# A change to a kernel

A Trainium2 kernel in raw Bass. Each change is traced through the code before it is run; then its result is given, and at the end why.

## The inputs

From the reference program:

~~~python
D_MODEL = 2048
BATCH = 1
SEQ = 256
DEPTH = 1
ATTN_WIDTH = D_MODEL // 2
ATTN_HEAD_DIM = 128
N_ATTN_HEADS = ATTN_WIDTH // ATTN_HEAD_DIM
SSM_WIDTH = D_MODEL - ATTN_WIDTH
SSM_HEAD_DIM = 64
N_SSM_HEADS = SSM_WIDTH // SSM_HEAD_DIM
N_SSM_GROUPS = 2
SSM_HEADS_PER_GROUP = N_SSM_HEADS // N_SSM_GROUPS
D_STATE = 128
SSM_CONV = 4
SSM_CHUNK = 256
SSM_CONV_CH = SSM_WIDTH + 2 * N_SSM_GROUPS * D_STATE
MOBA_BLOCK = 256
MOBA_TOPK = 3
MOBA_Q_CHUNK = 32
REL_BUCKETS = 32
REL_MAX_DIST = 128
FFN_DIM = 5632
FFN_CONV = 3
IN_COLS = 3 * ATTN_WIDTH + 2 * SSM_WIDTH + 2 * N_SSM_GROUPS * D_STATE + N_SSM_HEADS
EPS = 1e-6
GRID_W = 64
MEM_LEN = 256
NA_HEADS = 8
NA_HEAD_DIM = 128
NA_WIDTH = NA_HEADS * NA_HEAD_DIM
NA_ROWS_MAX = 8
NA_COLS = 16
MLA_HEADS = 8
MLA_Q_RANK = 512
MLA_KV_RANK = 256
MLA_NOPE_DIM = 128
MLA_ROPE_DIM = 64
MLA_V_DIM = 128
MLA_QK_DIM = MLA_NOPE_DIM + MLA_ROPE_DIM
MLA_WIDTH = MLA_HEADS * MLA_V_DIM
ROPE_THETA = 10000.0
Q_BLOCK = 128
X_HEADS = 4
def setup_inputs(seed=0):
    out = dict(first_inputs(seed))
    for name, value in second_inputs(seed + 1).items():
        if name != "x":
            out[name + "_2"] = value
    return out
def setup_inputs(seed=0):
    import zlib
    import numpy as np
    out = dict(_drawn_inputs(seed))
    spreads = {}
    factors = {'norm_mix_g': 2.761,
     'conv_ssm_b': 8.0,
     'd_skip': 4.111,
     'ssm_norm_g': 3.47,
     'norm_ffn_g': 3.278,
     'conv_ffn_b': 8.0,
     'ln_mix_2': 2.926,
     'q_norm_2': 8.0,
     'kv_norm_2': 4.916,
     'na_out_norm_2': 5.122,
     'mla_out_norm_2': 5.479,
     'ln_mem_2': 8.0,
     'mem_norm_2': 8.0,
     'ln_ffn_2': 5.037,
     'final_norm_2': 2.789}
    for name, (base, spread) in spreads.items():
        noise = np.random.default_rng([zlib.crc32(name.encode()), seed]).standard_normal(out[name].shape)
        drawn = base * np.exp(spread * noise) if base else spread * noise
        out[name] = __import__('jax').numpy.asarray(drawn.astype(out[name].dtype))
    for name, factor in factors.items():
        out[name] = (out[name] * factor).astype(out[name].dtype)
    return out
~~~

## The kernel

This version passes the check below. Parts that the changes do not touch are left out, as marked.

~~~python
from contextlib import ExitStack
import numpy as np
import concourse.bass as bass
from concourse import mybir
F32 = mybir.dt.float32
F32R = mybir.dt.float32r
I32 = mybir.dt.int32
ALU = mybir.AluOpType
ACT = mybir.ActivationFunctionType
AX_X = mybir.AxisListType.X
P = 128
D = 2048
S = 256
# ... lines 14 to 25 left out
REL = 512
GRID = 64
# ... lines 28 to 39 left out
G0, _g = {}, 0
for _name, _n in GROUPS:
    G0[_name] = _g
# ... lines 43 to 46 left out
ADA_AT, ADA_TURN, ADA_LAST, ADA_SEM = [], [], [], []
# ... lines 48 to 89 left out
NORM = {_n: _i + 1 for _i, _n in enumerate(["mem", "mix", "mixs", "moba", "ffn", "lnmix", "qkv", "na", "mla"])}
# ... lines 91 to 115 left out
def block_program(nc, stream, ada, xT, memT, vecs, consts, onehot, relb, rpb_dram, fin_row, out, rel_small,
                  rel_dram, k_dram, v_dram):
    ctx = ExitStack()
    with ctx:
        def sb(name, shape, dt=F32):
            return ctx.enter_context(nc.sbuf_tensor(name, shape, dt))
        def sem(name):
            return ctx.enter_context(nc.semaphore(name))
# ... lines 124 to 129 left out
        arena = sb("arena", [P, 15 * 1024])
        with nc.sbuf_tensor("work", [P, 4096], F32) as work, nc.sbuf_tensor("rstd", [P, 3 * S], F32) as rstd:
# ... lines 132 to 139 left out
        ones = sb("ones", [P, P])
        mod = sb("mod", [P, 6, 16])
        small = sb("small", [P, 64])
# ... lines 143 to 156 left out
        qx_r, kx_r = region(0, 16), region(2, 16)
# ... lines 158 to 168 left out
        ps = ctx.enter_context(nc.psum_tensor("ps", [P, 8, 512], F32))
        tab_row = stage_v[0:8, 0:REL]
        dt_row = stage_v[0:16, REL:REL + S]
        def xtok(t, lo, n):
            half, at = lo // 512, lo % 512
            return stage_v[:, lo:lo + n] if t == 0 else v_r[:, half, 512 + at:512 + at + n]
        scratch = arena[:, 14336:15360]
        row_a, row_b, row_c = rstd[:, 0:S], rstd[:, S:2 * S], rstd[:, 2 * S:3 * S]
# ... lines 177 to 180 left out
        EARLY4 = arena[:, 10240:11264]
        fin_ln = small[:, 48:64]
        fin_sq, fin_v, fin_u, fin_y = small[:, 48:56], small[:, 56:58], small[:, 58:60], small[:, 60:62]
# ... lines 184 to 187 left out
        def tok(i, t):
            return small[:, 40 + 4 * i + t:41 + 4 * i + t]
        tok_v, tok_u = small[:, 16:18], small[:, 18:20]
        TOKENS = {"na": small[:, 20:22], "mla": small[:, 22:24], "lnmem": small[:, 24:26], "lnffn": small[:, 40:42]}
# ... lines 192 to 195 left out
        def quad_turned_at(q):
            return ps[:, 4 + 2 * (q % 2):6 + 2 * (q % 2), :].rearrange("p b (c t) -> p (b c) t", t=S)
        def staging(k):
# ... lines 199 to 204 stand in the diff
            return sq[:, k % 2, 0:n * S].rearrange("p (c t) -> p c t", t=S)
        def tmp_of(k):
            return tmp[:, k % 2, :].rearrange("p (c t) -> p c t", t=S)
# ... lines 208 to 213 left out
        def early(k):
            return arena[:, 10240 + k * S:10240 + (k + 1) * S]
# ... lines 216 to 219 left out
        def stage(g):
            return arena[:, g * 1024:(g + 1) * 1024]
# ... lines 222 to 229 left out
        evac = [sem("evac0"), sem("evac1")]
# ... lines 231 to 234 left out
        fold_ready, dts_ready, zsq_ready = sem("fold_ready"), sem("dts_ready"), sem("zsq_ready")
# ... lines 236 to 242 left out
        reload_done, y_scaled = sem("reload_done"), sem("y_scaled")
# ... lines 244 to 260 left out
        r_ready, r_summed, row_ready = sem("r_ready"), sem("r_summed"), sem("row_ready")
        tok_ps, tok_ready = sem("tok_ps"), sem("tok_ready")
        last_res, last_sq = sem("last_res"), sem("last_sq")
        wa_pair, log_ready, root_ready = sem("wa_pair"), sem("log_ready"), sem("root_ready")
        fs_ready, fh_ready, fl_ready = sem("fs_ready"), sem("fh_ready"), sem("fl_ready")
        xr_ready, mod_scaled = sem("xr_ready"), sem("mod_scaled")
        taps_ready = sem("taps_ready")
# ... lines 268 to 273 stand in the diff
        def const(name, a=0, b=None):
            width = dict(CONST)[name]
# ... lines 276 to 284 left out
        def acc_tok(G):
            return ps[:, 2 * (G % 2):2 * (G % 2) + 2, :]
        def acc_b(c):
            return ps[:, 4 + 2 * c:6 + 2 * c, :].rearrange("p b (c t) -> p (b c) t", t=S)
        def ada_slot(n):
            at = ADA_AT[n] - 15360
            return arena[:, ADA_AT[n]:ADA_AT[n] + 1024] if at < 0 else work[:, 3072 + at:4096 + at]
# ... lines 292 to 305 left out
        def _(sp):
# ... lines 307 to 311 left out
            def ada_row(n):
# ... lines 313 to 320 left out
                if n == ADA_X:
                    sp.wait_ge(r_ready, NORM["mixs"])
# ... lines 323 to 391 left out
        def _(pool):
            pool.memset(ones[:, :], 1.0).then_inc(ones_ready, 1)
# ... lines 394 to 403 left out
        def _(act):
# ... lines 405 to 419 left out
            def group_done(halves):
                act.wait_ge(half_used, halves)
# ... lines 422 to 425 left out
            def square2(k, src, n=4):
                if k >= 2:
                    act.wait_ge(sq2_done, k - 1)
                act.activation(sq2(k, n), src, ACT.Square).then_inc(sq2_ready, 1)
            def res_quad(q):
                return res[:, 4 * q:4 * q + 4, :]
            def operand(name, q, at, free):
# ... lines 433 to 435 left out
                act.copy(a_hi[:, at:at + 4, :], tmp_of(k)).then_inc(ah_ready, 1)
            def load_bias(u, kind, h):
                slot = bias[:, u % 2, :]
                if kind == "moba":
                    for qt in range(2):
                        src = bass.AP(rel_dram.tensor, h * P * REL + S - 1 - P * qt, [[REL - 1, P], [1, seen(u, qt)]])
                        act.dma_start(slot[:, keys(u, qt)], src).then_inc(bias_landed[u % 2], 16)
                else:
                    act.dma_start(slot, rpb_dram[h]).then_inc(bias_landed[u % 2], 16)
            def exp_head(u):
                act.wait_ge(max_ready, u + 1)
                src = logit[:, u % 2, :] if u < 16 else ps[:, 4 + u % 2, :]
                for qt in range(2):
                    ins = act.activation(prob[:, u % 2, keys(u, qt)], src[:, keys(u, qt)],
                                         ACT.Exp, bias=small[:, 4 * (u % 2) + qt:4 * (u % 2) + qt + 1],
                                         scale=1.0 if u < 16 else 192 ** -0.5,
# ... lines 452 to 461 left out
            def head_operand(u, queries, at, gain, free):
# ... lines 463 to 466 left out
                act.activation(a_hi[:, at, :], o, ACT.Copy, scale=gain).then_inc(ah_ready, 1)
# ... lines 468 to 471 left out
            act.activation(small[:, 16:32], col("c", 0, 16), ACT.Silu).then_inc(c_ready, 1)
            memory = region(0, 16)
            def memory_pair(k):
                if k >= 4:
                    act.wait_ge(mem_low, k - 3)
                for j in range(2):
                    c = 2 * k + j
                    act.activation(mem_scaled(k)[:, j, :], memory[:, c, :], ACT.Copy, scale=col("mem_g", c))
                    ins = act.activation(a_hi[:, c, :], memory[:, c, :], ACT.Copy, scale=col("mem_g", c))
# ... lines 481 to 491 left out
            act.dma_start(con[:, :], consts).then_inc(s_const, 16)
            def spill_out(g):
# ... lines 494 to 499 stand in the diff
                t = tmp_of(k)
                for j in range(4):
                    c = 4 * q + j
                    ins = act.activation(t[:, j, :], t[:, j, :], ACT.Identity, bias=mod[:, 1, c:c + 1],
                                         scale=mod[:, 0, c:c + 1])
                ins.then_inc(tmp_ready, 1)
                operand("mix", q, 4 * q, 58 + 2 * q)
            for h in range(2, 64):
# ... lines 508 to 513 left out
                    act.wait_ge(rel_row, 1)
                    act.dma_start(rel_small, tab_row).then_inc(scr_stored, 16)
                if h in (29, 31, 33, 35):
# ... lines 517 to 533 stand in the diff
                    act.wait_ge(mod_scaled, 1)
                    mix_operand(0)
# ... lines 536 to 546 stand in the diff
            spill_out(7)
            for g in range(2):
                spill_out(g)
            hx, hb, hq = H0["xs"], H0["bz"], H0["qkv"]
            def rel_rows(j):
                dst = bass.AP(rel_dram.tensor, 2 * j * P * REL, [[REL, P], [P * REL, 2], [1, REL]])
                src = bass.AP(rel_small.tensor, 2 * j * REL, [[0, P], [REL, 2], [1, REL]])
                act.dma_start(dst, src).then_inc(scr_stored, 16)
            def first_taps(name, g, j, par):
                act.wait_ge(half_used, H0[name] + 8 * g + 8)
                for c in range(4):
                    act.activation(conv[:, par, c, :], acc(G0[name] + g)[:, c, :], ACT.Identity,
                                   scale=col("cs_w", 4 * (4 * j + c) + 3), bias=col("cs_b", 4 * j + c))\
# ... lines 560 to 563 left out
            def conv_silu(G, dst, par):
                act.wait_ge(evac[G % 2], G // 2 + 1)
                act.activation(dst, conv[:, par], ACT.Silu).then_inc(silu_ready, 1)
# ... lines 567 to 594 left out
            def qkv_out(g):
# ... lines 596 to 604 left out
                else:
                    j = g - 4
                    act.copy(v_r[:, :, 512 * j:512 * j + 512], acc_tok(G)).then_inc(evac[G % 2], 1)
# ... lines 608 to 661 left out
            act.wait_ge(r_summed, NORM["mixs"])
            rows2 = rstd[:, 0:2 * S]
            act.activation(rows2, ps[:, 6, :], ACT.Ln, scale=1.0 / 512, bias=small[:, 36:37]).then_inc(log_ready, 1)
            act.wait_ge(log_ready, 1)
            act.activation(rows2, rows2, ACT.Exp, scale=-0.5).then_inc(root_ready, 1)
# ... lines 667 to 702 left out
            act.wait_ge(r_summed, NORM["ffn"])
            act.activation(row_b, ps[:, 4, 0:S], ACT.Ln, scale=1.0 / D, bias=small[:, 36:37]).then_inc(log_ready, 1)
            act.wait_ge(log_ready, 2)
            act.activation(row_a, row_b, ACT.Exp, scale=-0.5).then_inc(root_ready, 1)
# ... lines 707 to 788 left out
            def res_turned(q):
                if q == 0:
                    act.wait_ge(tok_ready, 2)
# ... lines 792 to 833 left out
            def side(i):
# ... lines 835 to 842 left out
                if i in (14, 15):
                    j = i - 14
                    G = G0["ukv"] + 2 + j
                    group_done(H0["ukv"] + 3 + j)
                    if j == 0:
                        act.wait_ge(tok_ready, 3)
                    for t in range(2):
                        ins = act.activation(v2_r[:, t, 512 * j:512 * j + 512], acc_tok(G)[:, t, :], ACT.Copy,
                                             scale=tok(1, t))
# ... lines 852 to 871 left out
            hb2, hx = H0["wb2"], H0["xq"]
            his(hb2 + 5, 2)
# ... lines 874 to 881 stand in the diff
                residual_ready(from_)(q)
                for t in range(2):
# ... lines 884 to 912 left out
            def exp_x(u):
                act.wait_ge(max_ready, u + 1)
                for qt in range(2):
                    ins = act.activation(prob[:, u % 2, qt * S:(qt + 1) * S], ps[:, 4, qt * S:(qt + 1) * S],
                                         ACT.Exp, bias=small[:, 4 * (u % 2) + qt:4 * (u % 2) + qt + 1],
                                         scale=512 ** -0.5,
# ... lines 919 to 923 left out
            def xq_staged(x):
                if x == 0:
                    act.wait_ge(tok_ready, 4)
                stage_out(4 + x, G0["xq"] + x, hx + 8 * x + 8, lambda t: token("lnmem", t))
            def xo_high(q, src):
                act.wait_ge(half_used, hx + 26 + 2 * q)
                act.copy(a_hi[:, 4 * q:4 * q + 4, :], src).then_inc(ah_ready, 1)
# ... lines 931 to 972 left out
            def gate_silu(g, i=None):
                halves = hg + 8 * g + 8
                act.wait_ge(half_used, halves if i is None else i * 16 + halves)
                for t in range(2):
                    ins = act.activation(conv[:, g % 2, t, :], acc_tok(G0["gu"] + g)[:, t, 0:S], ACT.Silu,
                                         scale=tok(0, t))
                ins.then_inc(silu_ready, 1)
            his(hg + 12, 3)
            act.wait_ge(tok_ready, 5)
# ... lines 982 to 1001 left out
            def fin2_square(q, t):
                at = 2048 + q % 2 * 1024 + 512 * t
# ... lines 1004 to 1010 left out
            def fin2_scaled(t):
                act.wait_ge(fin_ready, t + 1)
                for q in range(2):
                    y = res_tok(q)[:, t, :]
                    act.activation(y, y, ACT.Copy, scale=fin_y[:, t:t + 1]).then_inc(out_scaled if q == 0 else out_own, 1)
# ... lines 1016 to 1028 left out
        def _(pe):
# ... lines 1030 to 1033 left out
            def half_T(h, out4, c0, first, last, chunks=4, i=None, step=0):
# ... lines 1035 to 1037 left out
                for k in range(2):
                    for f in range(chunks):
# ... lines 1040 to 1042 left out
                        pe.matmul(o, w_hi[:, h % SLOTS, w], a_lo[:, c0 + k, :], start=False, stop=False,
                                  skip_group_check=True)
# ... lines 1045 to 1130 left out
            def half_of(kind, name, n, per=8, c0=0, al=None):
                g, s = n // per, n % per
                G, h = G0[name] + g, H0[name] + n
                if s == 0:
                    pe.wait_ge(evac[G % 2], G // 2)
                if al is not None and s % 2 == 0:
                    al_quad(al + s // 2 + 1)
                if kind == "T":
                    half_T(h, acc(G), c0 + 2 * s, s == 0, s == per - 1)
                else:
                    half_N(h, acc_tok(G), c0 + 2 * s, s == 0, s == per - 1)
            def ada_sum(s, bank=7, at=0):
                pe.wait_ge(fold_ready, 2 * s + 2)
# ... lines 1144 to 1146 left out
                for r in range(4):
                    mm = pe.matmul(ps[32 * r:32 * r + 32, bank, at:at + 16], const("fold"), blocks[:, r, :],
                                   start=True, stop=True, skip_group_check=True)
                mm.then_inc(ada_summed, 1)
            def row_sums(name, *sums_):
                pe.wait_ge(r_ready, NORM[name])
                for o, parts in sums_:
                    for k, r in enumerate(parts):
                        mm = pe.matmul(o, ones[:, :], r, start=k == 0, stop=k == len(parts) - 1,
                                       skip_group_check=True)
                mm.then_inc(r_summed, 1)
            def token_sums(name, o, part_):
                pe.wait_ge(r_ready, NORM[name])
                for t in range(2):
                    mm = pe.matmul(o[:, t:t + 1], part_[:, t * P:(t + 1) * P], ones[:, 0:1], start=True, stop=True,
                                   skip_group_check=True)
                mm.then_inc(r_summed, 1)
            def transposed(src, o):
                for t in range(2):
# ... lines 1166 to 1172 stand in the diff
                    pe.matmul(ps[0:8, 1, 0:S], tab_rel, tab_hot[:, 0:S],
# ... lines 1174 to 1187 stand in the diff
                if n == 62:
                    ada_sum(1)
# ... lines 1190 to 1196 stand in the diff
            G, h = G0["dt"], H0["dt"]
            pe.wait_ge(evac[G % 2], G // 2)
            wait_half(h)
            wait_half(h + 1)
            o = acc_tok(G)[0:16, 0, 0:S]
            for k in range(16):
                w = slice(k * 16, (k + 1) * 16)
                pe.matmul(o, w_hi[:, h % 4, w], a_hi[:, k, :], start=k == 0, stop=False, skip_group_check=True)
                pe.matmul(o, w_hi[:, h % 4, w], a_lo[:, k, :], start=False, stop=False, skip_group_check=True)
                mm = pe.matmul(o, w_lo[:, h % SLOTS, w], a_hi[:, k, :], start=False, stop=k == 15,
                               skip_group_check=True)
            mm.then_inc(half_used, 2)
            def turn_steps():
                pe.wait_ge(dt_copied, 1)
                for t in range(2):
                    mm = pe.transpose(acc_tok(G0["dt"])[:, 1, 16 * t:16 * t + 16], dt_row[:, t * P:(t + 1) * P],
                                      ident[0:16, 0:16])
                mm.then_inc(dt_turned, 1)
            for n in range(24):
# ... lines 1216 to 1219 left out
                half_of("T", "bz", n)
# ... lines 1221 to 1231 left out
            pe.wait_ge(fold_ready, 7)
# ... lines 1233 to 1241 left out
            for g in range(2):
                pe.matmul(ps[:, 4 + g, 0:S], bc_r[:, g, 0:P], bc_r[:, 2 + g, :], start=True, stop=True,
                          skip_group_check=True)
                pe.matmul(ps[:, 4 + g, S:S + P], bc_r[:, g, P:S], bc_r[:, 2 + g, P:S], start=True,
                          stop=True, skip_group_check=True).then_inc(gram_ready, 1)
            def segment(h):
# ... lines 1248 to 1255 left out
                for k, r in enumerate((seg_hi, seg_lo)):
                    mm = pe.matmul(o[:, P:S], ones_r[:, :], r[:, h % 2, S:S + P], start=False, stop=k == 1,
                                   skip_group_check=True)
# ... lines 1259 to 1285 left out
            def scores(u):
# ... lines 1287 to 1289 left out
                if u == 1:
                    pe.wait_ge(fold_ready, ADA_X // 16)
# ... lines 1292 to 1295 left out
                for qt in range(2):
                    o = ps[:, 4 + u % 2, keys(u, qt)]
                    a = slice(qt * P, (qt + 1) * P)
                    if u < 16:
                        mm = pe.matmul(o, q_r[:, h, a], k_r[:, h, 0:seen(u, qt)], start=True, stop=True,
                                       skip_group_check=True)
                    else:
                        pe.matmul(o, qn_r[:, h, a], kn_r[:, h, :], start=True, stop=False, skip_group_check=True)
                        mm = pe.matmul(o, ckv_r[:, h // 2, a], ckv_r[:, 6 + h % 2, :], start=False, stop=True,
                                       skip_group_check=True)
# ... lines 1306 to 1309 left out
            def turn(u):
# ... lines 1311 to 1314 left out
                if u < 8:
                    for kt, qt in ((0, 0), (0, 1), (1, 1)):
                        at = keys(u, qt).start + kt * P
# ... lines 1318 to 1364 left out
            for p in range(2):
                for s in range(4):
# ... lines 1367 to 1369 left out
                    for k in range(2):
                        for f in range(2 * p, 2 * p + 2):
                            w = slice(k * 512 + f * P, k * 512 + (f + 1) * P)
                            o, c = acc(G)[:, f, :], 2 * s + k
                            pe.matmul(o, w_hi[:, h % SLOTS, w], a_hi[:, c, :], start=c == 0 and f % 2 == 0, stop=False,
                                      skip_group_check=True)
# ... lines 1376 to 1384 left out
            pe.wait_ge(row_ready, 2)
            pe.wait_ge(r_ready, NORM["ffn"])
# ... lines 1387 to 1396 left out
            mm.then_inc(r_summed, 1)
# ... lines 1398 to 1413 left out
            def down(name, hs0):
# ... lines 1415 to 1437 left out
                def last_step(n):
                    pe.wait_ge(hl_ready, hs0 + n + 1)
                    for t in range(2):
                        a = slice(t * P, (t + 1) * P)
                        for s in range(4):
# ... lines 1443 to 1446 left out
                            for k in range(2):
                                w = slice(k * 512, k * 512 + 512)
                                pe.matmul(o, a_hi[:, c0 + k, a], w_hi[:, h % SLOTS, w], start=False, stop=False,
                                          skip_group_check=True)
                                pe.matmul(o, a_lo[:, c0 + k, a], w_hi[:, h % SLOTS, w], start=False, stop=False,
                                          skip_group_check=True)
# ... lines 1453 to 1499 left out
            def rotate(G, chunks):
                pe.wait_ge(evac[G % 2], G // 2)
                for j, c in enumerate(chunks):
                    mm = pe.matmul(acc(G)[:, j, :], const("rot"), ckv_r[:, c, :], start=True, stop=True,
                                   skip_group_check=True)
# ... lines 1505 to 1512 left out
            pe.wait_ge(row_ready, 3)
# ... lines 1514 to 1529 left out
            pe.matmul(ps[:, 5, 0:S], const("rot"), ckv_r[:, 6, :], start=True, stop=True,
                      skip_group_check=True).then_inc(rot_ready, 1)
# ... lines 1532 to 1537 left out
            pe.wait_ge(row_ready, 4)
# ... lines 1539 to 1580 left out
            pe.wait_ge(tok_ready, 3)
            scores(8)
            for u in range(8, 24):
# ... lines 1584 to 1589 left out
                if u == 18:
                    pe.wait_ge(row_ready, 5)
# ... lines 1592 to 1602 left out
            def xq_half(n):
                half_of("N", "xq", n, al=al_before("lnmem") if n < 8 else None)
            def xo_half(n):
# ... lines 1606 to 1609 left out
                if g == 0 and s % 2 == 0:
                    al_quad(al_before("xo") + s // 2 + 1)
                half_N(H0["xo"] + n, acc_tok(G), 2 * s, s == 0, s == 7)
# ... lines 1613 to 1618 stand in the diff
                        mm = pe.matmul(ps[:, 4, qt * S:(qt + 1) * S], qx_r[:, 4 * x + c, qt * P:(qt + 1) * P],
                                       kx_r[:, 4 * x + c, :], start=c == 0, stop=c == 3, skip_group_check=True)
                mm.then_inc(s_ready, 1)
# ... lines 1622 to 1629 left out
            def values_x(u):
# ... lines 1631 to 1636 left out
                for c in range(4):
                    for kt in range(2):
                        w = slice((4 * x + c) * P, (4 * x + c + 1) * P)
                        mm = pe.matmul(x_out()[:, c, :], vx_r[:, kt, w], probT[:, u % 2, kt * S:(kt + 1) * S],
                                       start=kt == 0, stop=kt == 1, skip_group_check=True)
# ... lines 1642 to 1648 stand in the diff
                if n % 8 == 7 and n < 32:
                    turn_x(24 + n // 8)
                if n % 8 == 1 and n > 8:
# ... lines 1652 to 1658 left out
            for n in range(16):
                half_of("N", "gu", n, al=al_before("lnffn") if n < 8 else None)
            groups("N", "gu", 2, 22)
            down("down2", 22)
        @block.vector
        def _(dve):
# ... lines 1665 to 1672 left out
            def ada_narrow(n):
# ... lines 1674 to 1697 left out
                at = 32 * (hs % 2) + 16 * u
# ... lines 1699 to 1703 left out
                else:
                    ins.then_inc(fold_ready, 1)
                    dve.wait_ge(fold_ready, hs + 1)
            def ada_row(n):
# ... lines 1708 to 1711 left out
                if k == 0 and hs >= 2:
                    dve.wait_ge(fold_ready, hs - 1 if n < NARROW else hs)
# ... lines 1714 to 1727 left out
            def fold_half(hs, sums):
                s, p = hs // 2, hs % 2
                at = 13312 if hs >= 10 else 12288 if hs == 8 else 11264
                t = arena[:, at:at + 1024]
                dve.wait_ge(fold_ready, hs) if hs else None
# ... lines 1733 to 1736 left out
                dve.tensor_reduce(folded[:, s % 2, 32 * p:32 * p + 32], t.rearrange("p (b i) -> p b i", i=32), AX_X,
                                  ALU.add).then_inc(fold_ready, 1)
# ... lines 1739 to 1743 left out
            def ada_mod(s, bank=7, at=0):
                dve.wait_ge(ada_summed, s + 1)
                sl = ADA_ORDER[s]
                dve.tensor_tensor(mod[:, s, :], ps[:, bank, at:at + 16], col("b_ada", 16 * sl, 16), ALU.add)\
                   .then_inc(mod_ready, 1)
                dve.wait_ge(mod_ready, s + 1)
                if sl in (1, 4):
                    g = col("mix_g" if sl == 1 else "ffn_g", 0, 16)
                    dve.scalar_tensor_tensor(out=mod[:, s, :], in0=mod[:, s, :], scalar=1.0, in1=g,
                                             op0=ALU.add, op1=ALU.mult).then_inc(mod_scaled, 1)
                    dve.wait_ge(mod_scaled, 1 if sl == 1 else 2)
            def root(v, u, y):
                link(dve.tensor_scalar(u.bitcast(I32), v.bitcast(I32), 1, None, ALU.logical_shift_right))
                settle()
                link(dve.tensor_scalar(y.bitcast(I32), u.bitcast(I32), -1.0, float(0x5F3759DF), ALU.mult,
                                       ALU.add))
                settle()
                for _ in range(3):
                    link(dve.scalar_tensor_tensor(out=u, in0=v, scalar=-0.5, in1=y, op0=ALU.mult,
                                                  op1=ALU.mult))
                    settle()
                    link(dve.tensor_tensor(u, u, y, ALU.mult))
                    settle()
                    link(dve.scalar_tensor_tensor(out=y, in0=u, scalar=1.5, in1=y, op0=ALU.add,
                                                  op1=ALU.mult))
                    settle()
            def means(name, *sums_):
                dve.wait_ge(r_summed, NORM[name])
# ... lines 1772 to 1774 left out
            def add_up(k, dst, n=4):
                dve.wait_ge(sq2_ready, k + 1)
                dve.tensor_reduce(dst, sq2(k, n).rearrange("p c t -> p t c"), AX_X, ALU.add).then_inc(sq2_done, 1)
            def joined(k, first, dst):
                dve.wait_ge(sq2_done, k + 1)
                dve.tensor_reduce(dst, first.rearrange("p (c t) -> p t c", t=S), AX_X, ALU.add).then_inc(r_ready, 1)
            def parts_ready(k):
                dve.wait_ge(sq2_done, k + 1)
                dve.engine_nop().then_inc(r_ready, 1)
            def low(name, q, at, src):
                dve.wait_ge(ah_ready, al_before(name) + q + 1)
                dve.tensor_tensor(a_lo[:, at:at + 4, :], src, a_hi[:, at:at + 4, :].bitcast(F32),
                                  ALU.subtract).then_inc(al_ready, 1)
            def low_of_ring(name, q, at):
                low(name, q, at, tmp_of(tmp_before(name) + q))
            def res_quad(q):
                return res[:, 4 * q:4 * q + 4, :]
            def token_scaled(name, q, n):
                if q >= 2:
# ... lines 1794 to 1801 stand in the diff
                        ins = dve.transpose(y[:, :, :, 32 * a:32 * a + 32], x[:, :, :, 32 * b:32 * b + 32])
                return ins
            def stage_turned(k, G, dst):
                dve.wait_ge(evac[G % 2], G // 2 + 1)
                turned(staging(k), dst).then_inc(staged_turned, 1)
            def quad_in(name, q):
                if q >= 2:
                    dve.wait_ge(al_ready, al_before(name) + q - 1)
                turned(res_tok(q), quad_turned_at(q)).then_inc(quad_turned, 1)
# ... lines 1811 to 1817 left out
            def out_residual(q, G, halves, name=None):
                dve.wait_ge(half_used, halves)
                for t in range(2):
                    y = res_tok(q)[:, t, :]
                    ins = dve.scalar_tensor_tensor(out=y, in0=acc_tok(G)[:, t, :], scalar=token(name, t) if name else 1.0,
# ... lines 1823 to 1825 left out
            def token_norm(name, n):
# ... lines 1827 to 1833 left out
                dve.engine_nop().then_inc(tok_ready, 1)
            def out_rows(dst, G, row, halves, n=4):
                dve.wait_ge(half_used, halves)
                dve.tensor_tensor(dst, acc(G)[:, 0:n, :], over_chunks(row, n), ALU.mult).then_inc(evac[G % 2], 1)
            def tok_copy(at, n, src, width=2):
                dve.wait_ge(tok_ps, n)
                dve.tensor_copy(small[:, at:at + width],
                                ps[:, 7, src:src + width * P].rearrange("p (t n) -> p t n", n=P)[:, :, 0])\
                   .then_inc(tok_ready, 1)
            def front(u):
                dve.wait_ge(s_ready, u + 1)
                src = ps[:, 4 + u % 2, :]
                neg = small[:, 4 * (u % 2):4 * (u % 2) + 2]
                lo = keys(u, 0).start
                if u < 16:
# ... lines 1849 to 1856 left out
                    src = logit[:, u % 2, :]
# ... lines 1858 to 1881 left out
            def heads_sum(n, src, dst):
                dve.wait_ge(hsq_ready, n)
                dve.tensor_reduce(dst, src.rearrange("p c t -> p t c"), AX_X, ALU.add).then_inc(r_ready, 1)
# ... lines 1885 to 1912 left out
            def convolve(dst, src, w, b, taps, signal, extra=None, first=None):
# ... lines 1914 to 1917 left out
                for shift in range(1, taps):
                    if first is None or shift > 1:
                        settle(extra)
                    for c in range(4):
                        if first is not None and shift == 1:
                            dve.wait_ge(tap_ready, first + c // 2 * 2 + 2)
                        ins = dve.scalar_tensor_tensor(out=dst[:, c, shift:S], in0=src[:, c, 0:S - shift],
                                                       scalar=w(c, taps - 1 - shift),
                                                       in1=dst[:, c, shift:S], op0=ALU.mult, op1=ALU.add)
# ... lines 1927 to 1935 left out
            dve.engine_nop().then_inc(evac[G % 2], 1)
            link(dve.memset(tab_row[:, S:REL], MASKED))
            dve.memset(small[:, 36:37], EPS)
# ... lines 1939 to 1946 left out
            add_up(0, early(0))
            add_up(1, early(1))
# ... lines 1949 to 1951 left out
            dve.tensor_copy(tab_row[:, 0:S], ps[0:8, 1, 0:S]).then_inc(rel_row, 1)
            add_up(2, early(2))
# ... lines 1954 to 1974 stand in the diff
                    if q == 3:
                        joined(7, EARLY4, row_b)
                if h == 40:
                    boundary(0)
                if h == 43:
                    means("mix", (ps[:, 6, 0:S], D))
                    root(ps[:, 6, 0:S], ps[:, 6, S:2 * S], row_a)
                if h == 62:
                    boundary(1)
                ada_rows(rows_by(h))
                if h in (45, 48):
                    q = (45, 48).index(h)
# ... lines 1987 to 2004 left out
            dve.tensor_copy(dt_row, acc_tok(G)[0:16, 0, 0:S]).then_inc(dt_copied, 1)
# ... lines 2006 to 2020 left out
            dve.wait_ge(fold_ready, 6)
# ... lines 2022 to 2090 left out
            dve.engine_nop().then_inc(r_ready, 1)
# ... lines 2092 to 2142 left out
            dve.engine_nop().then_inc(row_ready, 1)
# ... lines 2144 to 2172 left out
            dve.engine_nop().then_inc(evac[G % 2], 1)
            dve.wait_ge(r_summed, NORM["ffn"])
            dve.engine_nop().then_inc(sq2_done, 1)
# ... lines 2176 to 2238 left out
            dve.wait_ge(fold_ready, 10)
# ... lines 2240 to 2299 left out
            root(v1, u1, row_c)
            link(dve.scalar_tensor_tensor(out=v2, in0=v2, scalar=1.0 / D, in1=row_c, op0=ALU.mult, op1=ALU.mult))
            settle()
            link(dve.tensor_tensor(v2, v2, row_c, ALU.mult))
            settle()
            link(dve.tensor_scalar(v2, v2, EPS, None, ALU.add))
            settle()
            root(v2, u2, row_b)
            dve.tensor_tensor(row_a, row_b, row_c, ALU.mult).then_inc(row_ready, 1)
# ... lines 2309 to 2315 stand in the diff
            add_up(K0["qkv"] + 1, part(1), n=2)
            parts_ready(21)
            def win2_out(dst, g):
                stage_turned(g - 2, win2_group(g), dst)
# ... lines 2320 to 2337 left out
            def turned_in_banks(n, G, chunks):
# ... lines 2339 to 2345 left out
                dve.engine_nop().then_inc(rot_done, 1)
            turned_key()
            win2_out(q_r[:, 4:8, :], 3)
            means("qkv", (ps[:, 6, 0:S], 512), (ps[:, 6, S:2 * S], 256))
            root(ps[:, 6, :], ps[:, 5, :], rstd[:, S:3 * S])
# ... lines 2351 to 2357 stand in the diff
                for t in range(2):
                    ins = dve.tensor_scalar(dst[:, t, :], acc_tok(G)[:, t, :], tok(i, t), None, ALU.mult)
# ... lines 2360 to 2364 left out
            def side(i):
# ... lines 2366 to 2370 left out
                if i == 9:
                    out_rows(qn_r[:, 0:4, :], G0["uq"] + 1, row_b, hq2 + 4)
                if i == 10:
                    out_rows(qn_r[:, 4:8, :], G0["uq"] + 2, row_b, hq2 + 6)
                if i == 11:
                    turned_in_banks(2, G0["rot"], 4)
                if i == 13:
                    out_rows(kn_r[:, 4:8, :], G0["ukv"] + 1, row_c, hk2 + 2)
                if i in (20, 22, 26, 30):
                    mix_out("wa2", (20, 22, 26, 30).index(i), "na")
# ... lines 2381 to 2386 left out
            for u in range(8, 24):
# ... lines 2388 to 2404 left out
                if u == 17:
                    dve.wait_ge(r_summed, NORM["na"])
                    dve.tensor_scalar(tok_v, ps[:, 6, S:S + 2], 1.0 / 1024, EPS, ALU.mult, ALU.add).then_inc(row_ready, 1)
                    dve.wait_ge(row_ready, 5)
                    root(tok_v, tok_u, TOKENS["na"])
            late_low(23)
            heads_sum(24, qn_r, part(0))
            dve.wait_ge(r_summed, NORM["mla"])
# ... lines 2413 to 2415 left out
            root(v, u, TOKENS["mla"])
# ... lines 2417 to 2422 left out
                    turned_low("lnmem", q - 1)
            turned_low("lnmem", 3)
# ... lines 2425 to 2433 stand in the diff
                    xo_low(2, x_out())
                dve.wait_ge(s_ready, u + 1)
                neg = small[:, 4 * (u % 2):4 * (u % 2) + 2]
                link(dve.tensor_reduce(neg, ps[:, 4, :].rearrange("p (q k) -> p q k", q=2), AX_X, ALU.max,
                                       negate=True))
# ... lines 2439 to 2444 stand in the diff
            ho = H0["xo"]
            def xo_out(q):
# ... lines 2447 to 2461 left out
            def gated(g):
                G, base = G0["gu"] + g, 25 + g + 1
                dve.wait_ge(silu_ready, base)
                dve.tensor_tensor(conv[:, g % 2, 2:4, :], acc_tok(G)[:, :, S:2 * S], conv[:, g % 2, 0:2, :], ALU.mult)                   .then_inc(evac[G % 2], 1)
# ... lines 2466 to 2492 left out
            def last_out(q, t):
                dve.wait_ge(tok_done, 2 * t + q - 1)
                token_residual(q, t, acc_tok(G0["down2"] + q)).then_inc(last_y, 1)
# ... lines 2496 to 2549 left out
    both = np.stack([gate.reshape(k, -1, 256), value.reshape(k, -1, 256)], axis=2)
# ... lines 2551 to 2556 left out
    after = (p[:, None] > p[None, :]).astype(np.float32)
# ... lines 2558 to 2576 left out
def _near(rpb):
# ... lines 2578 to 2582 left out
    row, at = np.broadcast_arrays(7 + r - 2 * qt - q // GRID, np.clip(15 - c + k, 0, 30))
# ... lines 2584 to 2624 left out
    turned = lambda x: x[0].T.reshape(16, P, S).transpose(1, 0, 2)
# ... lines 2626 to 2644 left out
~~~

## The check

Each version is built for the chip and then run in the instruction-level simulator with its race detector on. The run must end, and the outputs must be finite and agree with the reference within bounds. A version can fail by a data race, a semaphore race, a deadlock, NaN or inf, wrong values, a read of memory that it has not written, or a refusal by the build. The simulator fills memory that was never written with NaN and refuses most reads of bytes that still belong to an earlier tile.

## Change 1, to the kernel above

~~~diff
--- before.py
+++ after.py
@@ -199,6 +199,9 @@
             at = k % 2 * 1024
             s = arena[:, 12288 + at:13312 + at] if k < 4 else work[:, at:at + 1024]
             return s.rearrange("p (t n) -> p t n", t=2)
+        def key_stage(g):
+            at = 12288 + g * 1024 if g < 2 else g * 1024
+            return arena[:, at:at + 1024].rearrange("p (t n) -> p t n", t=2)
         def over_chunks(row, n):
             return row.unsqueeze(1).broadcast_to([P, n, S])
         def sq2(k, n=4):
@@ -268,6 +271,7 @@
         fg_ready, hsq_ready = sem("fg_ready"), sem("hsq_ready")
         staged_turned = sem("staged_turned")
         ckv_high, ckv_low = sem("ckv_high"), sem("ckv_low")
+        keys_landed, keys_turned = sem("keys_landed"), sem("keys_turned")
         tsq_ready, quad_turned = sem("tsq_ready"), sem("quad_turned")
         def col(name, i=0, n=1):
             return vec[:, V0[name] + i:V0[name] + i + n]
@@ -494,6 +498,13 @@
                 G = G0["xk"] + g
                 act.wait_ge(evac[G % 2], G // 2 + 1)
                 act.dma_start(k_dram[g] if g < 4 else v_dram[g - 4], stage(g)).then_inc(spill[g], 16)
+            MEMORY_OUT = (10, 18, 26, 34, 42, 50, 57)
+            def memory_out(g):
+                G = G0["xk"] + g
+                st = stage(g).rearrange("p (t n) -> p t n", t=2)
+                for t in range(2):
+                    ins = act.activation(st[:, t, :], acc_tok(G)[:, t, :], ACT.Copy, scale=tok(0, t))
+                ins.then_inc(evac[G % 2], 1)
             def mix_operand(q):
                 k = tmp_before("mix") + q
                 act.wait_ge(xr_ready, q + 1)
@@ -517,17 +528,13 @@
                     q = (29, 31, 33, 35).index(h)
                     act.wait_ge(s_res[q], 16)
                     square2(K0["mix"] + q, res_quad(q))
-                if h in (44, 50, 57):
-                    g = (44, 50, 57).index(h)
-                    group_done(40 + 8 * g)
-                    G = G0["xv"] + g
+                if h in MEMORY_OUT:
+                    g = MEMORY_OUT.index(h)
+                    group_done(8 + 8 * g)
                     if g == 0:
                         act.wait_ge(tok_ready, 1)
-                    st = stage(4 + g).rearrange("p (t n) -> p t n", t=2)
-                    for t in range(2):
-                        ins = act.activation(st[:, t, :], acc_tok(G)[:, t, :], ACT.Copy, scale=tok(0, t))
-                    ins.then_inc(evac[G % 2], 1)
-                    if g == 2:
+                    memory_out(g)
+                    if g == 6:
                         spill_out(6)
                 if h == 61:
                     act.wait_ge(mod_ready, 2)
@@ -536,11 +543,7 @@
                 if h == 62:
                     mix_operand(1)
             group_done(64)
-            G = G0["xv"] + 3
-            st = stage(7).rearrange("p (t n) -> p t n", t=2)
-            for t in range(2):
-                ins = act.activation(st[:, t, :], acc_tok(G)[:, t, :], ACT.Copy, scale=tok(0, t))
-            ins.then_inc(evac[G % 2], 1)
+            memory_out(7)
             mix_operand(2)
             his(67, 1)
             mix_operand(3)
@@ -874,8 +877,8 @@
             act.wait_ge(r_ready, NORM["mla"])
             act.wait_ge(al_ready, al_before("mla") + 8)
             for j in range(4):
-                act.dma_start(kx_r[:, 4 * j:4 * j + 4, :], k_dram[j].rearrange("p (c t) -> p c t", t=S))\
-                   .then_inc(reload_done, 16)
+                act.dma_start(key_stage(j), k_dram[j].rearrange("p (t n) -> p t n", t=2)).then_inc(keys_landed, 16)
+            for j in range(4):
                 act.dma_start(vx_r[:, :, 512 * j:512 * j + 512], v_dram[j].rearrange("p (t n) -> p t n", t=2))\
                    .then_inc(reload_done, 16)
             def squares(name, q, from_):
@@ -1166,7 +1169,6 @@
                     mm = pe.transpose(o[:, t * P:(t + 1) * P], src[:, t * P:(t + 1) * P], ident)
                 mm.then_inc(tok_ps, 1)
             ident = const("ident")
-            early4 = [early(k) for k in range(4)]
             for n in range(64):
                 if n == 2:
                     pe.wait_ge(rel_landed, 32)
@@ -1174,14 +1176,17 @@
                               start=True, stop=True).then_inc(rel_ps, 1)
                 if n == 8:
                     pe.wait_ge(ones_ready, 1)
-                    row_sums("mem", (ps[:, 7, 0:S], early4))
+                    pe.wait_ge(r_ready, NORM["mem"])
+                    for t in range(2):
+                        for k in range(4):
+                            mm = pe.matmul(ps[:, 7, t:t + 1], early(k)[:, t * P:(t + 1) * P], ones[:, 0:1], start=k == 0,
+                                           stop=k == 3, skip_group_check=True)
+                    mm.then_inc(r_summed, 1)
                 if n == 8:
                     pe.wait_ge(rel_row, 1)
                 if n == 40:
                     pe.wait_ge(s_const, 16)
-                    pe.wait_ge(row_ready, 1)
-                    pe.wait_ge(fold_ready, 2)
-                    transposed(row_c, ps[:, 7, S:2 * S])
+                    pe.wait_ge(tok_ready, 1)
                     ada_sum(0)
                 if n == 43:
                     row_sums("mix", (ps[:, 6, 0:S], [row_b]))
@@ -1190,7 +1195,7 @@
                 if n < 8:
                     pe.wait_ge(mem_low, n + 1)
                 if n < 32:
-                    half_of("T", "xk", n)
+                    half_of("N", "xk", n)
                 else:
                     half_of("N", "xv", n - 32)
             groups("T", "xs", 0, 2, al=al_before("mix"))
@@ -1613,6 +1618,7 @@
             def scores_x(u):
                 x = u - 24
                 pe.wait_ge(staged_turned, 5 + x)
+                pe.wait_ge(keys_turned, 2 * x + 2)
                 pe.wait_ge(exp_done, u)
                 for qt in range(2):
                     for c in range(4):
@@ -1642,7 +1648,7 @@
                 mm.then_inc(o_ready, 1)
             for n in range(8):
                 xq_half(n)
-            pe.wait_ge(reload_done, 128)
+            pe.wait_ge(reload_done, 64)
             for n in range(40):
                 if n % 8 == 4 and n < 32:
                     scores_x(24 + n // 8)
@@ -1794,8 +1800,8 @@
                     dve.wait_ge(al_ready, al_before(name) + q - 1)
                 dve.tensor_tensor(tmp_of(tmp_before(name) + q), res_quad(q), over_chunks(row_a, 4), ALU.mult)\
                    .then_inc(xr_ready, 1)
-            def turned(src, dst):
-                for a in range(4):
+            def turned(src, dst, rows=range(4)):
+                for a in rows:
                     for b in range(4):
                         x = src[32 * a:32 * a + 32].rearrange("p t (c n) -> p c t n", c=4)
                         y = dst[32 * b:32 * b + 32].rearrange("p c (t n) -> p c t n", t=2)
@@ -1954,21 +1960,13 @@
             add_up(3, early(3))
             parts_ready(3)
             ada_rows(4)
-            v, u = ps[:, 7, 0:S], ps[:, 7, S:2 * S]
+            v, u = ps[:, 7, 0:2], ps[:, 7, 2:4]
             means("mem", (v, D))
-            root(v, u, row_c)
+            root(v, u, small[:, 40:42])
             dve.engine_nop().then_inc(row_ready, 1)
-            def boundary(s):
-                ada_mod(s)
-                if s == 0:
-                    tok_copy(40, 1, S)
-                    dve.wait_ge(tok_ready, 1)
+            dve.engine_nop().then_inc(tok_ready, 1)
+            boundary = ada_mod
             for h in range(7, 64):
-                if h % 8 == 0 and h <= 32:
-                    g = h // 8 - 1
-                    G = G0["xk"] + g
-                    st = stage(g).rearrange("p (c t) -> p c t", t=S)
-                    out_rows(st, G, row_c, h)
                 if h in (30, 32, 34, 36):
                     q = (h - 30) // 2
                     add_up(K0["mix"] + q, early(q))
@@ -2309,7 +2307,7 @@
             dve.wait_ge(row_ready, 3)
             hw2 = H0["win2"]
             out_rows(ckv_r[:, 0:4, :], win2_group(0), row_a, hw2 + 8)
-            tok_copy(40, 3, 0, 4)
+            tok_copy(40, 1, 0, 4)
             out_rows(ckv_r[:, 4:7, :], win2_group(1), row_a, hw2 + 16, 3)
             dve.wait_ge(tok_ready, 2)
             add_up(K0["qkv"], part(0))
@@ -2351,7 +2349,7 @@
             dve.engine_nop().then_inc(row_ready, 1)
             win2_out(k_r[:, 0:4, :], 4)
             win2_out(k_r[:, 4:8, :], 5)
-            tok_copy(44, 4, S)
+            tok_copy(44, 3, S)
             dve.wait_ge(tok_ready, 3)
             def out_tok(dst, G, i, halves):
                 dve.wait_ge(half_used, halves)
@@ -2425,9 +2423,17 @@
             token_norm("lnmem", 8)
             def xo_low(q, src):
                 low("xo", q, 4 * q, src)
+            def keys_half(g, part_):
+                if g == 0 and part_ == 0:
+                    dve.wait_ge(keys_landed, 64)
+                turned(key_stage(g), kx_r[:, 4 * g:4 * g + 4, :], rows=(2 * part_, 2 * part_ + 1)).then_inc(keys_turned, 1)
+            keys_half(0, 0)
+            keys_half(0, 1)
             for x in range(4):
                 u = 24 + x
                 stage_turned(u - 20, G0["xq"] + x, qx_r[:, 4 * x:4 * x + 4, :])
+                if x < 3:
+                    keys_half(x + 1, 0)
                 if x == 2:
                     xo_low(0, qx_r[:, 0:4, :])
                 if x == 3:
@@ -2439,6 +2445,8 @@
                 settle()
                 dve.tensor_scalar(neg, neg, 512 ** -0.5, None, ALU.mult).then_inc(max_ready, 1)
                 back(u)
+                if x < 3:
+                    keys_half(x + 1, 1)
                 if x == 2:
                     xo_low(1, qx_r[:, 4:8, :])
             xo_low(3, x_out())
~~~

### Trace

1. The diff, in order:
- `key_stage(g)`: arena 12288, 13312, 2048, 3072, 1024 floats each. Two new semaphores, `keys_landed` and `keys_turned`.
- ACT: `memory_out(g)` at h = 10, 18, 26, 34, 42, 50, 57, plus 7 after the loop. It scales `acc_tok` by `tok(0, t)` into `stage(g)` and increments `evac`.
- ACT reload: four k loads to `key_stage`, four v loads to `vx_r`, counted apart.
- PE: the "mem" sums become columns 0 and 1 of bank 7. At n = 40 `transposed(row_c, ...)` goes. `xk` becomes kind "N". `scores_x` waits on `keys_turned`. `reload_done` goes from 128 to 64.
- DVE: `turned` takes `rows`. The "mem" root is two columns into `small[:, 40:42]`, followed by `tok_ready`. The `out_rows` for xk go. `tok_copy` counts go from 3 to 1 and from 4 to 3. `keys_half` is added.

2. Mem sums. For t = 0, k runs 0..3 with `start` at k = 0 and `stop` at 3, then t = 1 follows. The second start clears bank 7's written bits but not column 0's data, and column 0 receives no further matmul (the Trainium skill's PSUM page: bits are cleared, not data). `o` is [128,1], from `early(k)[:, 128 columns]` as stationary and `ones[:, 0:1]` as moving; the shapes fit. `r_ready` >= 1 and `ones_ready` precede it. `r_summed` rises once, as before.

3. Root on two columns. `v = ps[:, 7, 0:2]`, `u = ps[:, 7, 2:4]`, y in SBUF. Each two-input op has one PSUM input and one SBUF input: v with y, u with y. Outputs are 4-byte. u is written by the shift before it is read. `root` ends in `settle()`, so the later `engine_nop` increments `tok_ready` to 1 after y is written. ACT waits for `tok_ready` 1 at g = 0, so the scale is written first.

4. Does moving evacuation to ACT deadlock? PE at n = 16 needs group 0 evacuated; ACT does that at h = 10 after `half_used` 8 and `tok_ready` 1. The latter needs the PE sums at n = 8, which precede half 8 and need nothing from `memory_out`. At n = 24, group 1 is needed and is done at h = 18, waiting for 16. The last trip, g = 7, waits for 64. Each `evac` parity receives four increments in group order, one engine, and `spill_out` still waits `G // 2 + 1`. No cycle appears here.

5. Does `memory_out(0)` overwrite live memory input? `stage(0..3)` is arena 0..4096, the memory region. ACT's own reads in `memory_pair` come earlier on its queue, and `half_used` 8 requires `mem_low` 8 on PE. This is the same condition under which DVE overwrote it before.

6. n = 40 on PE. `row_ready` 1 and `fold_ready` 2 waits go; `ada_sum(0)` contains `pe.wait_ge(fold_ready, 2)` itself (2*0 + 2). Its write to bank 7 columns 0:16 covers the old v and u, which DVE finished before `tok_ready` 1, awaited here. Ordered.

7. Key staging. `qx_r = region(0, 16)` and `kx_r = region(2, 16)` are both live with 4096 floats each, so the region unit must keep them disjoint; `region`'s body is left out. With qx at 0..4095, `key_stage(2)` covers chunks 8..11 and `key_stage(3)` covers 12..15. DVE turns g = 2 during x = 1, before `stage_turned` of x = 2 writes 8..11; g = 3 is turned during x = 2, before x = 3. Both sides are on DVE, reads first. Stages 0 and 1 lie at 12288..14335; `staging(k)` for k >= 4 uses `work`, so no clash is printed.

8. Counts. `keys_turned` is 2 before the loop, 4 after x = 0, 6 after x = 1, 8 after x = 2. `scores_x` asks 2, 4, 6, 8. DVE's x = 0 half (1,1) comes after `back(24)`, which needs only the scores of x = 0. No cycle. `keys_landed` 64 is the full sum of four loads; `reload_done` 64 is likewise. `turned` with rows (0,1) then (2,3) covers all source blocks a = 0..3.

9. `tok_ps`. It is incremented once per `transposed` call, whose body covers t = 0, 1 and therefore 256 columns. In the old code, call 1 was the mem row, awaited by `tok_copy(40, 1, S)`. Then `tok_copy(40, 3, 0, 4)` reads `ps[:, 7, 0:512]` at columns 0, 128, 256, 384: two calls' output, numbers 2 and 3. Then `tok_copy(44, 4, S)` is call 4. One call was removed, so the numbering becomes 1, 2 for the pair and 3 for the last. The last was changed from 4 to 3, matching. The pair's wait went from 3 to 1, where the second transpose carries 2.

10. Does anything else order that second transpose before the copy? On DVE, the preceding waits are `row_ready` 3, its own, and `half_used` hw2 + 8 in `out_rows`. PE waits for `row_ready` 3 before a stretch that is left out, where the transposes of freshly made rows must stand. The hw2 + 8 count could order them only if both precede the eighth half; those lines are not printed. `out_rows` of group 1, waiting hw2 + 16, comes after the copy. So in the printed code nothing covers the second call: DVE reads bank 7 columns 256 and 384 while PE may be writing them. The skill's PSUM page says a TensorE write and a VectorE read in one bank and quadrant at once collide, whichever columns. If the race is not flagged, `small[:, 42:44]` takes stale bank contents.

11. The third call: `tok_copy(44, 3, S)` needs all three, correct. It also means PE rewrites S:2S for call 3; `row_ready` 4 from DVE after the copy orders that.

12. Weighing: the mem path, evacuation, staging and key counts close. The wait lowered by two for one removed increment leaves an unordered PSUM read against a PE transpose, to be met by the race detector before any output comparison. The forecast is a data race on bank 7, with the hidden PE position as the remaining doubt.

Verdict before the run: it fails with a data race (chance of passing: 14 in 100).

### Result

The version failed with a data race.

~~~text
PsumBankConflict: PSUM bank conflict (core 0): DVE READ(ps) and the earlier PE WRITE(ps) both use PSUM bank 7, partitions 0-31, and nothing orders them: the earlier instruction is PE instruction #7590 and engine DVE is only synchronized with PE instructions through #7588.
Prior Instruction I-10174 :  PE Matmult out=[dt.float32@ps_set+3968:[[4096, 128], [1, 128]]] in=[dt.float32@con_set+384:[[1184, 128], [1, 128]], dt.float32@rstd_set+640:[[768, 128], [1, 128]]] start_tensor_calc=True stop_tensor_calc=True is_transpose=True tile_size=(128, 128) tile_position=(0, 0)  update:S[tok_ps]++1
Current Instruction I-15921 : DVE TensorCopy wait:S[tok_ps]>=1 out=[dt.float32@small_set+40:[[64, 128], [1, 4]]] in=[dt.float32@ps_set+3584:[[4096, 128], [128, 4]]]  update:S[tok_ready]++1
  Fil
~~~

## Trying a fix

Steps 9 and 10 found this fault. The message's S[tok_ps]>=1 is `tok_copy(40, 1, 0, 4)`; its PE transpose, out at ps_set+3968, fills columns 384:512 of bank 7 from rstd_set+640, row_c, and is the pair's second call. The wait must count 2.

~~~diff
--- before.py
+++ after.py
@@ -2308,5 +2308,5 @@
             hw2 = H0["win2"]
             out_rows(ckv_r[:, 0:4, :], win2_group(0), row_a, hw2 + 8)
-            tok_copy(40, 1, 0, 4)
+            tok_copy(40, 2, 0, 4)
             out_rows(ckv_r[:, 4:7, :], win2_group(1), row_a, hw2 + 16, 3)
             dve.wait_ge(tok_ready, 2)
~~~

With the mem transposition gone, the pair raises tok_ps to 1 and 2, so a wait for 2 covers both transposes, and the third copy's wait for 3 already fits. The wait adds no cycle, since the old code waited for the same call under number 3. The remaining risk is a later fault in the key staging or `keys_turned`, where `region` and the life of arena 12288 to 14335 are not printed. Chance of passing: 77 in 100.

The patched version failed with a data race.

~~~text
RaceCondition: Single-core race (core 0)
WRITE(arena) without proper synchronization with prior op READ(arena) which is DVE instruction #1767, but this WRITE is only synchronized with DVE instructions through #1766.
Prior Instruction I-16545 : DVE StreamTranspose out=[dt.float32@arena_set+6208:[[15360, 32], [128, 8], [1, 32]]] in=[dt.float32@arena_set+985088:[[15360, 32], [128, 4], [512, 2], [1, 32]]] 
Current Instruction I-16556 : DVE StreamTranspose out=[dt.float32@arena_set+985088:[[15360, 32], [128, 8], [1, 32]]] in=[dt.float32@work_set+64:[[4096, 32], [128, 4], [512, 2], [1, 32]]] 
~~~

### A second try, on top of the first

The first fault is gone: no bank conflict shows, and a second fault, hidden behind it, is met later. I-16545 reads arena_set+985088, which is 64 * 15360 + 2048: partition 64, column 2048, `key_stage(2)`. Its output at 6208 lies in `kx_r` chunks 8 to 11, so it belongs to `keys_half(2, 1)` at the end of x = 1. I-16556 writes the same place from work_set+64: it is `stage_turned` at x = 2, into `qx_r[:, 8:12, :]`. Queue order alone stands between them, and step 7 took that as enough; DVE #1767 is not covered by any wait. The change set it off by staging key groups in `qx_r`. x = 3 has the same slip with `key_stage(3)`. DVE has to wait for its own turns, `keys_turned` 6 and 8, before those writes.

~~~diff
--- before.py
+++ after.py
@@ -2432,4 +2432,5 @@
             for x in range(4):
                 u = 24 + x
+                dve.wait_ge(keys_turned, 2 * x + 2)
                 stage_turned(u - 20, G0["xq"] + x, qx_r[:, 4 * x:4 * x + 4, :])
                 if x < 3:
~~~

Before each `stage_turned` the count asked is 2, 4, 6, 8, and all those increments come from `keys_half` calls issued earlier on DVE, so no deadlock arises. The later increments come after the wait. The last half's increment covers the transposes before it on the in-order engine, at x = 2 and x = 3 alike. The remaining risk is a later writer of arena 12288 to 14335 or of `kx_r` in lines left out, and the output values, not yet compared. Chance of passing: 80 in 100.

The patched version passed the check.

The run confirms that both faults are gone and the outputs agree; the patched version was not run on a chip. The first edit restores the needed count. The second cures the write at x = 2 and 3 but orders more than needed: at x = 0 and 1 `stage_turned` writes `qx_r` chunks 0 to 7, where no key group is staged, so those two waits are not needed. The message shows only the write at x = 2; the one at x = 3 is read from the printed code, and no run showed it.

## Why change 1 failed

The skill's PSUM page gives the first rule: two engines on one bank and quadrant need an order, whichever columns they touch. Before the change `tok_copy(40, 3, 0, 4)` waited for the pair's second call, which was then number 3. A chip would be exposed too (not run): on overlap that page gives `PSUM_COLLISION` and wrong reads, and a copy that ran early would put stale values in `small[:, 42:44]`.

The second rule comes from the second message: a DVE write over bytes that an earlier DVE instruction reads needs a wait or an explicit drain that covers the read, and the queue's order does not count as one. Before the change no such pair existed here: the k loads went straight into `kx_r`, and DVE read no keys out of `qx_r`. A wait for the last increment of each `keys_half` pair gives that order, because it belongs to the last transposes that read the stage. What a chip would do with this pair was not tried.

The trace in hindsight. The forecast was right. Step 9 decided it, by counting the calls anew, and step 10 named bank 7 and the second transpose. Step 10 left open where PE issues the pair, since those lines are left out; the first message settles that neither `hw2 + 8` nor another wait ordered the second call.

Step 7 placed the key stages correctly but closed a DVE read followed by a DVE write of the same arena bytes with "reads first". The second message shows that this is not enough for the check, so step 12's statement that staging closes does not hold. The patched version adds `dve.wait_ge(keys_turned, 2 * x + 2)` before that write. This second fault plays no part in the bank 7 conflict, which stopped the run before it could show.

To carry over. When a change removes an increment from a counting semaphore, renumber every later wait on it by exactly the increments removed, and check that a read of several producers' output waits for the last of them. When it stages data in a buffer that the same engine later overwrites, see that some wait or an explicit drain before the write covers the last read.
